# Reordering of the per-layer-embedding gate stage across the Tensor, Scalar and Vector engines

A Trainium2 kernel in raw Bass, reviewed for correctness before it was run.

## The reference

~~~python
import functools
import jax, jax.numpy as jnp
from jax import lax
import numpy as np
D_MODEL = 1024
BATCH = 1
SEQ = 512
DEPTH = 2
DEC_BATCH = 8
DEC_SEQ = 4
PAST_LEN = 2048
PAGE_SIZE = 128
HEAD_DIM = 64
N_HEADS_A = 6
D_A = N_HEADS_A * HEAD_DIM
D_B = 384
N_BLOCKS_B = 6
BLOCK_B = D_B // N_BLOCKS_B
N_HEADS_C = 4
DK_C = 64
DV_C = 64
D_C = N_HEADS_C * DV_C
D_MIX = D_A + D_B + D_C
DILATED_CONFIGS = ((128, 1), (512, 4), (2048, 16))
MAX_WINDOW = 2048
LOCAL_BLK = 128
CONV_W = 4
LRU_C = 8.0
MLSTM_CHUNK = 128
D_FF = 2816
D_PLE = 256
EPS = 1e-6
NEG = -1e30
SPLIT_SIZES = (D_A, D_A, D_A, D_B, D_B, D_C, D_C, D_C, D_C, N_HEADS_C, N_HEADS_C)
SPLIT_IDX = tuple(int(s) for s in np.cumsum(SPLIT_SIZES)[:-1])
N_IN = int(sum(SPLIT_SIZES))
kernel_name = "hybrid_dilated_rglru_mlstm_step"
def _rms(x, g):
    xf = x.astype(jnp.float32)
    y = xf * lax.rsqrt(jnp.mean(jnp.square(xf), axis=-1, keepdims=True) + EPS)
    return (y * g.astype(jnp.float32)).astype(x.dtype)
def _swiglu(x, wg, wu, wd):
    return (jax.nn.silu(x @ wg) * (x @ wu)) @ wd
def _dilated_prompt(q, k, v, window, dil):
    B, S, H, Dh = q.shape
    L = S // dil
    nb = -(-L // LOCAL_BLK)
    Lp = nb * LOCAL_BLK
    n_back = window // dil
    def to_blocks(t):
        t = t.reshape(B, L, dil, H, Dh)
        t = jnp.pad(t, ((0, 0), (0, Lp - L), (0, 0), (0, 0), (0, 0)))
        return t.reshape(B, nb, LOCAL_BLK, dil, H, Dh)
    def with_prev(t):
        prev = jnp.pad(t, ((0, 0), (1, 0), (0, 0), (0, 0), (0, 0), (0, 0)))[:, :nb]
        return jnp.concatenate([prev, t], axis=2)
    qb = to_blocks(q)
    kb = with_prev(to_blocks(k))
    vb = with_prev(to_blocks(v))
    s = jnp.einsum('bnqrhd,bnkrhd->bnrhqk', qb, kb).astype(jnp.float32) * (Dh ** -0.5)
    qi = jnp.arange(LOCAL_BLK)[:, None]
    ki = jnp.arange(2 * LOCAL_BLK)[None, :]
    dist = LOCAL_BLK + qi - ki
    band = (dist >= 0) & (dist <= n_back)
    not_first = jnp.arange(nb)[:, None, None] > 0
    valid = band[None] & (not_first | (ki >= LOCAL_BLK)[None])
    valid = valid[None, :, None, None]
    s = jnp.where(valid, s, NEG)
    m = jnp.max(s, axis=-1)
    p = jnp.where(valid, jnp.exp(s - m[..., None]), 0.0)
    den = jnp.sum(p, axis=-1)
    num = jnp.einsum('bnrhqk,bnkrhd->bnqrhd', p, vb.astype(jnp.float32))
    num = num.reshape(B, Lp, dil, H, Dh)[:, :L].reshape(B, S, H, Dh)
    def stat(t):
        return jnp.transpose(t, (0, 1, 4, 2, 3)).reshape(B, Lp, dil, H)[:, :L].reshape(B, S, H)
    return num, stat(m), stat(den)
def _dilated_sample(q, kc, vc, window, dil):
    B, T, H, Dh = q.shape
    W = kc.shape[1] - T
    n = window // dil + 1
    idx = W + jnp.arange(T)[:, None] - dil * jnp.arange(n)[None, :]
    valid = (idx >= 0)[None, :, None, :]
    flat = jnp.maximum(idx, 0).reshape(-1)
    kg = jnp.take(kc, flat, axis=1).reshape(B, T, n, H, Dh)
    vg = jnp.take(vc, flat, axis=1).reshape(B, T, n, H, Dh)
    s = jnp.einsum('bthd,btnhd->bthn', q, kg).astype(jnp.float32) * (Dh ** -0.5)
    s = jnp.where(valid, s, NEG)
    m = jnp.max(s, axis=-1)
    p = jnp.where(valid, jnp.exp(s - m[..., None]), 0.0)
    den = jnp.sum(p, axis=-1)
    num = jnp.einsum('bthn,btnhd->bthd', p, vg.astype(jnp.float32))
    return num, m, den
def _combine(parts):
    M = functools.reduce(jnp.maximum, [m for _, m, _ in parts])
    num = sum(nm * jnp.exp(m - M)[..., None] for nm, m, _ in parts)
    den = sum(d * jnp.exp(m - M) for _, m, d in parts)
    return num / den[..., None]
def _lin_op(left, right):
    a1, b1 = left
    a2, b2 = right
    return a1 * a2, a2 * b1 + b2
def _rglru(xb, conv_buf, h0, w):
    B, T, _ = xb.shape
    xp = jnp.concatenate([conv_buf.astype(xb.dtype), xb], axis=1)
    xc = w['conv_b'] + sum(xp[:, j:j + T] * w['conv_w'][j] for j in range(CONV_W))
    new_buf = xp[:, T:]
    xr = xc.reshape(B, T, N_BLOCKS_B, BLOCK_B)
    r = jax.nn.sigmoid(jnp.einsum('btnc,ncd->btnd', xr, w['w_rg_a']).reshape(B, T, D_B) + w['b_rg_a'])
    i = jax.nn.sigmoid(jnp.einsum('btnc,ncd->btnd', xr, w['w_rg_x']).reshape(B, T, D_B) + w['b_rg_x'])
    log_a = -LRU_C * r.astype(jnp.float32) * jax.nn.softplus(-w['lru_lambda'].astype(jnp.float32))
    a = jnp.exp(log_a)
    b = jnp.sqrt(-jnp.expm1(2.0 * log_a)) * (i * xc).astype(jnp.float32)
    b = b.at[:, 0].add(a[:, 0] * h0.astype(jnp.float32))
    _, h = lax.associative_scan(_lin_op, (a, b), axis=1)
    return h, h[:, -1], new_buf
def _mlstm_chunk(carry, inp):
    C, n, m = carry
    q, k, v, ig, lf = inp
    L = q.shape[1]
    b = jnp.cumsum(lf, axis=1)
    Dm = b[:, :, None, :] - b[:, None, :, :] + ig[:, None, :, :]
    causal = jnp.tril(jnp.ones((L, L), dtype=bool))[None, :, :, None]
    Dm = jnp.where(causal, Dm, NEG)
    inter = b + m[:, None, :]
    mt = jnp.maximum(inter, jnp.max(Dm, axis=2))
    Wt = jnp.exp(Dm - mt[:, :, None, :])
    wi = jnp.exp(inter - mt)
    A = Wt * jnp.einsum('bthd,bshd->btsh', q, k)
    num = jnp.einsum('btsh,bshd->bthd', A, v) + wi[..., None] * jnp.einsum('bthk,bhkv->bthv', q, C)
    den = jnp.sum(A, axis=2) + wi * jnp.einsum('bthk,bhk->bth', q, n)
    h = num / jnp.maximum(jnp.abs(den), jnp.exp(-mt))[..., None]
    m_new = mt[:, -1]
    ws = jnp.exp(b[:, -1:] - b + ig - m_new[:, None])
    wc = jnp.exp(b[:, -1] + m - m_new)
    C_new = wc[..., None, None] * C + jnp.einsum('bsh,bshk,bshv->bhkv', ws, k, v)
    n_new = wc[..., None] * n + jnp.einsum('bsh,bshk->bhk', ws, k)
    return (C_new, n_new, m_new), h
def _mlstm(q, k, v, ig, lf, C0, n0, m0):
    B, T = q.shape[:2]
    chunk = MLSTM_CHUNK if T % MLSTM_CHUNK == 0 else T
    nc = T // chunk
    def split(t):
        t = t.astype(jnp.float32)
        return jnp.moveaxis(t.reshape((B, nc, chunk) + t.shape[2:]), 1, 0)
    xs = (split(q), split(k), split(v), split(ig), split(lf))
    (C, n, m), h = lax.scan(_mlstm_chunk, (C0, n0, m0), xs)
    h = jnp.moveaxis(h, 0, 1).reshape(B, T, N_HEADS_C, DV_C)
    return h, C, n, m
def _token_mixing(u, w, cache):
    B, T, _ = u.shape
    z = u @ w['w_in']
    qa, ka, va, xb, gb, qc, kc, vc, oc, ic, fc = jnp.split(z, SPLIT_IDX, axis=-1)
    qa = qa.reshape(B, T, N_HEADS_A, HEAD_DIM)
    ka = ka.reshape(B, T, N_HEADS_A, HEAD_DIM)
    va = va.reshape(B, T, N_HEADS_A, HEAD_DIM)
    if cache is None:
        parts = [_dilated_prompt(qa, ka, va, wd, dl) for wd, dl in DILATED_CONFIGS]
        keep = min(MAX_WINDOW, T)
        new_k, new_v = ka[:, T - keep:], va[:, T - keep:]
        conv_buf = jnp.zeros((B, CONV_W - 1, D_B), u.dtype)
        h0 = jnp.zeros((B, D_B), jnp.float32)
        C0 = jnp.zeros((B, N_HEADS_C, DK_C, DV_C), jnp.float32)
        n0 = jnp.zeros((B, N_HEADS_C, DK_C), jnp.float32)
        m0 = jnp.zeros((B, N_HEADS_C), jnp.float32)
    else:
        k_cache, v_cache, conv_buf, h0, C0, n0, m0 = cache
        kcat = jnp.concatenate([k_cache.astype(ka.dtype), ka], axis=1)
        vcat = jnp.concatenate([v_cache.astype(va.dtype), va], axis=1)
        parts = [_dilated_sample(qa, kcat, vcat, wd, dl) for wd, dl in DILATED_CONFIGS]
        new_k, new_v = ka, va
    ya = _rms(_combine(parts).reshape(B, T, D_A).astype(u.dtype), w['g_out_a'])
    hb, hT, new_buf = _rglru(xb, conv_buf, h0, w)
    yb = _rms(jax.nn.gelu(gb) * hb.astype(u.dtype), w['g_out_b'])
    qc = qc.reshape(B, T, N_HEADS_C, DK_C)
    kc = kc.reshape(B, T, N_HEADS_C, DK_C) * (DK_C ** -0.5)
    vc = vc.reshape(B, T, N_HEADS_C, DV_C)
    igc = ic.astype(jnp.float32) + w['b_mlstm_i'].astype(jnp.float32)
    lfc = jax.nn.log_sigmoid(fc.astype(jnp.float32) + w['b_mlstm_f'].astype(jnp.float32))
    hc, C1, n1, m1 = _mlstm(qc, kc, vc, igc, lfc, C0.astype(jnp.float32),
                            n0.astype(jnp.float32), m0.astype(jnp.float32))
    hc = jax.nn.sigmoid(oc).reshape(B, T, N_HEADS_C, DV_C) * hc.astype(u.dtype)
    yc = _rms(hc, w['g_out_c'].reshape(N_HEADS_C, DV_C)).reshape(B, T, D_C)
    y = jnp.concatenate([ya, yb, yc], axis=-1) @ w['w_out']
    return y, (new_k, new_v, new_buf, hT, C1, n1, m1)
def _layer(x, pe, w, cache):
    f1 = _swiglu(_rms(x, w['g_f1_pre']), w['w_f1_gate'], w['w_f1_up'], w['w_f1_down'])
    x = x + 0.5 * _rms(f1, w['g_f1_post'])
    ymix, st = _token_mixing(_rms(x, w['g_mix_pre']), w, cache)
    x = x + _rms(ymix, w['g_mix_post'])
    f2 = _swiglu(_rms(x, w['g_f2_pre']), w['w_f2_gate'], w['w_f2_up'], w['w_f2_down'])
    x = x + 0.5 * _rms(f2, w['g_f2_post'])
    gate = jax.nn.sigmoid(_rms(x, w['g_ple_pre']) @ w['w_ple_gate'])
    x = x + _rms(gate * (pe.astype(x.dtype) @ w['w_ple_proj']), w['g_ple_post'])
    return x, st
def setup_inputs(seed: int = 0) -> dict:
    key = jax.random.key(seed)
    keys = iter(jax.random.split(key, 64))
    f32 = jnp.float32
    def nrm(shape, scale):
        return jax.random.normal(next(keys), shape, f32) * scale
    def gain(shape):
        return 1.0 + nrm(shape, 0.02)
    W_BUF = min(MAX_WINDOW, PAST_LEN)
    u = jax.random.uniform(next(keys), (DEPTH, D_B), f32, minval=0.9, maxval=0.999)
    s = u ** (1.0 / LRU_C)
    lam = jnp.log(s) - jnp.log1p(-s)
    return {
        'x_prompt': nrm((BATCH, SEQ, D_MODEL), 1.0),
        'x_sample': nrm((DEC_BATCH, DEC_SEQ, D_MODEL), 1.0),
        'cache_k': nrm((DEPTH, DEC_BATCH, W_BUF, N_HEADS_A, HEAD_DIM), 1.0),
        'cache_v': nrm((DEPTH, DEC_BATCH, W_BUF, N_HEADS_A, HEAD_DIM), 1.0),
        'state_conv': nrm((DEPTH, DEC_BATCH, CONV_W - 1, D_B), 1.0),
        'state_h': nrm((DEPTH, DEC_BATCH, D_B), 0.5),
        'state_C': nrm((DEPTH, DEC_BATCH, N_HEADS_C, DK_C, DV_C), 0.3),
        'state_n': nrm((DEPTH, DEC_BATCH, N_HEADS_C, DK_C), 0.3),
        'state_m': nrm((DEPTH, DEC_BATCH, N_HEADS_C), 1.0),
        'p_prompt': nrm((DEPTH, BATCH, SEQ, D_PLE), 1.0),
        'p_sample': nrm((DEPTH, DEC_BATCH, DEC_SEQ, D_PLE), 1.0),
        'g_f1_pre': gain((DEPTH, D_MODEL)),
        'w_f1_gate': nrm((DEPTH, D_MODEL, D_FF), D_MODEL ** -0.5),
        'w_f1_up': nrm((DEPTH, D_MODEL, D_FF), D_MODEL ** -0.5),
        'w_f1_down': nrm((DEPTH, D_FF, D_MODEL), D_FF ** -0.5),
        'g_f1_post': gain((DEPTH, D_MODEL)),
        'g_mix_pre': gain((DEPTH, D_MODEL)),
        'w_in': nrm((DEPTH, D_MODEL, N_IN), D_MODEL ** -0.5),
        'conv_w': nrm((DEPTH, CONV_W, D_B), CONV_W ** -0.5),
        'conv_b': nrm((DEPTH, D_B), 0.01),
        'w_rg_a': nrm((DEPTH, N_BLOCKS_B, BLOCK_B, BLOCK_B), BLOCK_B ** -0.5),
        'b_rg_a': nrm((DEPTH, D_B), 0.01),
        'w_rg_x': nrm((DEPTH, N_BLOCKS_B, BLOCK_B, BLOCK_B), BLOCK_B ** -0.5),
        'b_rg_x': nrm((DEPTH, D_B), 0.01),
        'lru_lambda': lam,
        'b_mlstm_i': nrm((DEPTH, N_HEADS_C), 0.1),
        'b_mlstm_f': jnp.linspace(3.0, 6.0, N_HEADS_C, dtype=f32)[None] + nrm((DEPTH, N_HEADS_C), 0.1),
        'g_out_a': gain((DEPTH, D_A)),
        'g_out_b': gain((DEPTH, D_B)),
        'g_out_c': gain((DEPTH, D_C)),
        'w_out': nrm((DEPTH, D_MIX, D_MODEL), D_MIX ** -0.5),
        'g_mix_post': gain((DEPTH, D_MODEL)),
        'g_f2_pre': gain((DEPTH, D_MODEL)),
        'w_f2_gate': nrm((DEPTH, D_MODEL, D_FF), D_MODEL ** -0.5),
        'w_f2_up': nrm((DEPTH, D_MODEL, D_FF), D_MODEL ** -0.5),
        'w_f2_down': nrm((DEPTH, D_FF, D_MODEL), D_FF ** -0.5),
        'g_f2_post': gain((DEPTH, D_MODEL)),
        'g_ple_pre': gain((DEPTH, D_MODEL)),
        'w_ple_gate': nrm((DEPTH, D_MODEL, D_MODEL), D_MODEL ** -0.5),
        'w_ple_proj': nrm((DEPTH, D_PLE, D_MODEL), D_PLE ** -0.5),
        'g_ple_post': gain((DEPTH, D_MODEL)),
    }
def reference(x_prompt, x_sample, cache_k, cache_v, state_conv, state_h, state_C, state_n, state_m,
              p_prompt, p_sample, g_f1_pre, w_f1_gate, w_f1_up, w_f1_down, g_f1_post, g_mix_pre,
              w_in, conv_w, conv_b, w_rg_a, b_rg_a, w_rg_x, b_rg_x, lru_lambda, b_mlstm_i, b_mlstm_f,
              g_out_a, g_out_b, g_out_c, w_out, g_mix_post, g_f2_pre, w_f2_gate, w_f2_up, w_f2_down,
              g_f2_post, g_ple_pre, w_ple_gate, w_ple_proj, g_ple_post):
    xp, xs = x_prompt, x_sample
    sp = [[] for _ in range(7)]
    ss = [[] for _ in range(7)]
    for i in range(DEPTH):
        w = dict(
            g_f1_pre=g_f1_pre[i], w_f1_gate=w_f1_gate[i], w_f1_up=w_f1_up[i], w_f1_down=w_f1_down[i],
            g_f1_post=g_f1_post[i], g_mix_pre=g_mix_pre[i], w_in=w_in[i], conv_w=conv_w[i],
            conv_b=conv_b[i], w_rg_a=w_rg_a[i], b_rg_a=b_rg_a[i], w_rg_x=w_rg_x[i], b_rg_x=b_rg_x[i],
            lru_lambda=lru_lambda[i], b_mlstm_i=b_mlstm_i[i], b_mlstm_f=b_mlstm_f[i],
            g_out_a=g_out_a[i], g_out_b=g_out_b[i], g_out_c=g_out_c[i], w_out=w_out[i],
            g_mix_post=g_mix_post[i], g_f2_pre=g_f2_pre[i], w_f2_gate=w_f2_gate[i],
            w_f2_up=w_f2_up[i], w_f2_down=w_f2_down[i], g_f2_post=g_f2_post[i],
            g_ple_pre=g_ple_pre[i], w_ple_gate=w_ple_gate[i], w_ple_proj=w_ple_proj[i],
            g_ple_post=g_ple_post[i])
        xp, st_p = _layer(xp, p_prompt[i], w, None)
        cache_i = (cache_k[i], cache_v[i], state_conv[i], state_h[i], state_C[i], state_n[i], state_m[i])
        xs, st_s = _layer(xs, p_sample[i], w, cache_i)
        for j in range(7):
            sp[j].append(st_p[j])
            ss[j].append(st_s[j])
    k_prompt, v_prompt, conv_prompt, h_prompt, C_prompt, n_prompt, m_prompt = [jnp.stack(a) for a in sp]
    k_sample, v_sample, conv_sample, h_sample, C_sample, n_sample, m_sample = [jnp.stack(a) for a in ss]
    return (xp, xs, k_prompt, v_prompt, k_sample, v_sample, conv_prompt, conv_sample,
            h_prompt, h_sample, C_prompt, C_sample, n_prompt, n_sample, m_prompt, m_sample)
_drawn_inputs = setup_inputs
def setup_inputs(seed=0):
    import zlib
    import numpy as np
    out = dict(_drawn_inputs(seed))
    spreads = {}
    factors = {'g_f1_post': 2.974,
     'b_rg_a': 24.224,
     'b_rg_x': 8.0,
     'g_out_a': 18.238,
     'g_out_b': 16.651,
     'g_out_c': 21.08,
     'g_mix_post': 3.218,
     'g_f2_pre': 5.156,
     'g_f2_post': 7.713,
     'g_ple_pre': 25.114,
     'g_ple_post': 11.722}
    for name, (base, spread) in spreads.items():
        noise = np.random.default_rng([zlib.crc32(name.encode()), seed]).standard_normal(out[name].shape)
        drawn = base * np.exp(spread * noise) if base else spread * noise
        out[name] = __import__('jax').numpy.asarray(drawn.astype(out[name].dtype))
    for name, factor in factors.items():
        out[name] = (out[name] * factor).astype(out[name].dtype)
    return out
~~~

## The kernel before

This version passed the check below.

Parts that the change does not touch are left out, as marked.

~~~python
import numpy as np
from contextlib import ExitStack
import concourse.bass as bass
from concourse import mybir
F32 = mybir.dt.float32
F32R = mybir.dt.float32r
ALU = mybir.AluOpType
ACT = mybir.ActivationFunctionType
EXP_LN = "natural_log_exp_and_others"
P = 128
DEPTH, D, SEQ, NB, NT = 2, 1024, 512, 8, 4
TOK = SEQ + NB * NT
HALF = TOK // 2
DFF, HD, HA, HC, DB, DPLE = 2816, 64, 6, 4, 384, 256
KT = D // P
FT = DFF // P
W_BUF = 2048
KEYS = 512 + 384
KEYS_NEW = 16
KS = KEYS + KEYS_NEW
EPS = 1e-6
NEG = -1e30
LOW = -3.0e38
SCALE = HD ** -0.5
ZXB, ZGB, ZGATE, ZQC, ZKC, ZVC, ZOC, ZQ, ZK, ZV, NZ = 0, 3, 6, 7, 9, 11, 13, 15, 18, 21, 24
Z_ORDER = (*range(ZXB, ZQC), ZOC, ZOC + 1, *range(ZQC, ZOC), *range(ZV, NZ), *range(ZK, ZV), *range(ZQ, ZK))
E_TURN, E_ROWS, E_MEM = 15, 16, 18
C_UP, C_DOWN, C_IN, C_OUT, C_PJ, C_PG = 2 * FT, 3 * KT, NZ, KT, 2, KT
CH_F1 = 0
CH_D1 = CH_F1 + C_UP
CH_IN = CH_D1 + C_DOWN
CH_OUT = CH_IN + C_IN
CH_F2 = CH_OUT + C_OUT
CH_D2 = CH_F2 + C_UP
CH_PJ = CH_D2 + C_DOWN
CH_PG = CH_PJ + C_PJ
CHUNKS = CH_PG + C_PG
DOWN_BLOCKS = (8, 7, 7)
C_OA = KT // 2
X_F1, X_D1, X_IN, X_OB = CH_F1, CH_D1, CH_IN, CH_OUT
X_OA = X_OB + KT
X_F2 = X_OA + C_OA
X_D2 = X_F2 + C_UP
X_PJ = X_D2 + C_DOWN
X_PG = X_PJ + C_PJ
X_ALL = X_PG + C_PG
A_BLOCKS = DB // P
B_BLOCKS = KT - A_BLOCKS
(G_F1PRE, G_F1POST, G_MIXPRE, G_MIXPOST, G_F2PRE, G_F2POST, G_PLEPRE, G_PLEPOST) = range(0, 64, 8)
CONV_W, CONV_B, B_RA, B_RX, LAM, G_A, G_B, G_C, B_I, B_F, NPAR = 64, 76, 79, 82, 85, 88, 91, 94, 96, 97, 98
D_HALF1, D_HALF2, D_SPNEG, D_SPPOS, ND = 0, 8, 16, 19, 22
K_ID, K_ONE, K_BLK = 0, 128, 256
K_PADD, K_PMUL = 384, 896
K_SADD = 1408
K_SMUL = K_SADD + KS
K_SELH = K_SMUL + KS
K_SEL2 = K_SELH + 512
K_RST = K_SEL2 + 256
RING = 4
NCONST = K_RST + TOK
CON = K_SADD - SEQ
S_CP, S_CS, S_HP, S_HS, NSB = 0, 9, 81, 84, 108
GELU_1 = 2.0 * (2.0 / np.pi) ** 0.5
GELU_3 = GELU_1 * 0.044715
PAIRS = 12
STEPS_A = 15
S_KA, S_KB, S_MAX, S_SUM, S_TURN = (2, 5), (3, 7), (3, 7), (4, 8), (5, 11)
S_VA, S_VB, S_COPY, S_OUT = (8, 12), (10, 13), (10, 13), (11, 14)
KV_HALF = 3 * KEYS // 2
N_F1, N_MIX, N_OUT, N_F2, N_PLE = 0, 2 * KT, 4 * KT, 5 * KT, 7 * KT
TAIL = (1, 4, 1, 1)
SQ_AT = [sum(KT + n for n in TAIL[:m]) for m in range(5)]
ADD_AT = [sum(KT - 3 + n for n in TAIL[:m]) for m in range(5)]
TAIL_AT = [sum(TAIL[:m]) for m in range(5)]
# ... lines 75 to 80 left out
EARLY = ((3, ZGB, ZXB), (4, ZGB + 1, ZXB + 1), (5, ZGB + 2, ZXB + 2), (6, ZVC, ZKC), (7, ZVC + 1, ZKC + 1))
Y_TILES = (ZGATE, ZQC, ZQC + 1, ZOC, ZOC + 1)
FILL_STEP, FILL_END = 3, 12
LINKS_ACT, LINKS_DVE, LINKS_POOL, LINKS_PE = 17, 59, 1, 0
# ... lines 85 to 101 left out
def build(nc, I, O):
    x_in, weights, par, rgw, consts, pe_in = I["x"], I["weights"], I["par"], I["rgw"], I["consts"], I["pe"]
    ctx = ExitStack()
    with ctx:
# ... lines 106 to 199 left out
        psum = ctx.enter_context(nc.psum_tensor("psum", [P, 8, 512], F32))
# ... lines 201 to 204 left out
        Y_FF, Y_Z = ([v[:, k] for k in range(KT)] for v in (y_ff, y_z))
        Y_OUT = [xl_y[:, k] for k in range(3)] + [z2[:, k] for k in Y_TILES]
# ... lines 207 to 213 left out
        def signal(name, per_layer, unit=1):
            return Signal(ctx.enter_context(nc.semaphore(name)), per_layer, unit)
# ... lines 216 to 261 left out
        sg_ready = signal("ple_sigmoid_ready", KT + 1)
        ye_ready = signal("ple_y_ready", KT + 1)
        tail_done = signal("first_half_done", TAIL_AT[4])
        act_steps = signal("scalar_steps", LINKS_ACT)
# ... lines 266 to 334 left out
        def _(sy):
# ... lines 336 to 358 left out
            for L in range(DEPTH):
# ... lines 360 to 367 left out
                if L == 0:
                    load_to(X_D1 + 5)
                    sy.wait_ge(used.sem, used.at(L, X_D1))
                    sy.dma_start(counts[:], consts[:, K_PMUL:K_PMUL + SEQ]).then_inc(counts_loaded.sem, 16)
                load_to(X_IN + 5)
                sy.wait_ge(used.sem, used.at(L, X_IN))
                sy.dma_start(xs[:, :, :, 0:3], I["sconv"][L]).then_inc(sb_loaded.sem, 16)
                sy.dma_start(h0[:], I["sh"][L]).then_inc(sb_loaded.sem, 16)
# ... lines 376 to 386 left out
                load_to(X_OB + 5)
                sy.wait_ge(used.sem, used.at(L, X_OB))
                sy.dma_start(sample_mask[:], consts[:, K_SADD:K_SADD + KS]).then_inc(mask_loaded.sem, 16)
                sy.wait_ge(z_ready.sem, z_ready.at(L, NZ))
# ... lines 391 to 407 left out
                load_to(X_D2 + 5)
                sy.wait_ge(used.sem, used.at(L, X_D2))
                sy.dma_start(pe_raw[:], pe_in[L]).then_inc(pe_loaded.sem, 16)
                load_to(X_ALL + 2)
# ... lines 412 to 419 left out
        def _(pe):
            def block3(t, G, b, rh, rl, first, last):
                w_h, w_l = wh[:, G % RING, b * P:(b + 1) * P], wl[:, G % RING, b * P:(b + 1) * P]
                for n, (w, r) in enumerate(((w_h, rh), (w_h, rl), (w_l, rh))):
                    for h in range(2):
                        ins = pe.matmul(T(t)[:, h, :], w, r[:, h, :], start=first and n == 0,
                                        stop=last and n == 2)
                return ins
            def tile(t, G, between=None):
                pe.wait_ge(lo.sem, G + 1)
                for k in range(KT):
                    if between is not None and k == 4:
                        between()
                    ins = block3(t, G, k, xh[:, k], xl[:, k], k == 0, k == KT - 1)
                ins.then_inc(used.sem, 1)
            def half_block(t, G, b, rh, rl, h, first, last):
                w_h, w_l = wh[:, G % RING, b * P:(b + 1) * P], wl[:, G % RING, b * P:(b + 1) * P]
                for n, (w, r) in enumerate(((w_h, rh), (w_h, rl), (w_l, rh))):
                    ins = pe.matmul(T(t)[:, h, :], w, r[:, h, :], start=first and n == 0, stop=last and n == 2)
                return ins
            def y_mean_square(L, m, h):
                pe.wait_ge(sq_added.sem, sq_added.at(L, add_count(m, KT - 2, h)))
                pe.matmul(T(0)[:, h, :], ones, acc[:, h, :], start=True, stop=False)
                pe.wait_ge(sq_ready.sem, sq_ready.at(L, tile_count(m, KT - 1, h)))
                pe.matmul(T(0)[:, h, :], ones, sq[:, 1, h, :], start=False, stop=True).then_inc(stat_done.sem, 1)
            def x_mean_square(L, hq):
                if L == 0 and hq == 0:
                    pe.wait_ge(const_loaded.sem, 16)
                pe.wait_ge(sx_added.sem, sx_added.at(L, 3 * hq + 3))
# ... lines 449 to 452 left out
            def first_tiles(L, q, G, hq, m=None):
                for h in range(2):
                    for k in range(KT):
                        if h == 0 and k == 3 and m is not None:
                            y_mean_square(L, m, 1)
                        pe.wait_ge(nl_ready.sem, nl_ready.at(L, q + h * KT + k + 1))
                        for t in range(3):
                            if h == 0 and k == 0:
                                pe.wait_ge(lo.sem, G + t + 1)
                            ins = half_block(t, G + t, k, xh[:, k], xl[:, k], h, k == 0, k == KT - 1)
                            if h and k == KT - 1:
                                ins.then_inc(used.sem, 1)
                pe.wait_ge(lo.sem, G + 4)
                for k in range(KT):
                    if k == 6:
                        x_mean_square(L, hq)
                    ins = block3(3, G + 3, k, xh[:, k], xl[:, k], k == 0, k == KT - 1)
                ins.then_inc(used.sem, 1)
            def gate_up(L, s):
                G = L * X_ALL + (X_F1, X_F2)[s]
                first_tiles(L, (N_F1, N_F2)[s], G, (0, 2)[s])
                n = s * FT
                with pe.Fori(0, FT // 2 - 1) as f:
                    for j in range(4):
# ... lines 477 to 479 left out
                        for k in range(KT):
                            ins = block3(j, G + j, k, xh[:, k], xl[:, k], k == 0, k == KT - 1)
                        ins.then_inc(used.sem, 1)
            def down(L, s):
                c = L * X_ALL + (X_D1, X_D2)[s]
                n = (s + 1) * FT
                for d in range(KT):
# ... lines 487 to 494 left out
                    for p in range(3):
                        pe.wait_ge(lo.sem, c + 1)
                        for b in range(DOWN_BLOCKS[p]):
# ... lines 498 to 500 left out
                            k += 1
                        ins.then_inc(used.sem, 1)
                        c += 1
                for h in range(2):
                    k = 0
                    for p in range(3):
                        if h == 0:
                            pe.wait_ge(lo.sem, c + p + 1)
                        for b in range(DOWN_BLOCKS[p]):
                            if h and k == 5:
                                y_mean_square(L, 2 * s, 0)
                            ins = half_block(3, c + p, b, hh[:, k], hl[:, k], h, k == 0, k == FT - 1)
                            k += 1
                        if h:
                            ins.then_inc(used.sem, 1)
                    if h == 0:
                        ins.then_inc(tail_done.sem, 1)
# ... lines 518 to 529 left out
            def mix_tensor(pe, L):
                G = L * X_ALL + X_IN
# ... lines 532 to 676 left out
                def fill(u, bank):
                    d, h = u // 2, u % 2
                    G = L * X_ALL + X_OB + d
# ... lines 680 to 685 left out
                    for n, (k, l, m) in enumerate(EARLY):
                        w_h, w_l = (v[:, G % RING, n * P:(n + 1) * P] for v in (wh, wl))
                        for o, (w, r) in enumerate(((w_h, zr[:, m, h, :]), (w_h, zr[:, l, h, :]), (w_l, zr[:, m, h, :]))):
                            ins = pe.matmul(psum[:, bank, 0:HALF], w, r, start=n == 0 and o == 0,
                                            stop=n == B_BLOCKS - 1 and o == 2)
                    ins.then_inc((used if h else fill_done).sem, 1)
                def scores(j):
                    c, qb = j // 4, j % 4
# ... lines 694 to 732 left out
                def sample_scores(g, half):
                    if half == 0 and g:
                        pe.wait_ge(spt_ready.sem, spt_ready.at(L, 2))
                    if half == 0 and g == 0:
                        pe.wait_ge(q_ready.sem, q_ready.at(L, 1))
                    for j in range(4):
# ... lines 739 to 829 left out
            def out_a(L):
                G = L * X_ALL + X_OA
                n = N_OUT + B_BLOCKS
                def done(ins, d):
                    ins.then_inc((used if d % 2 else part_done).sem, 1)
                for k in range(A_BLOCKS):
                    pe.wait_ge(nl_ready.sem, nl_ready.at(L, n + k + 1))
# ... lines 837 to 848 left out
                for h in range(2):
                    for d in range(4, KT):
# ... lines 851 to 858 left out
                        else:
                            ins.then_inc(tail_done.sem, 1)
                        if h and d == 5:
                            y_mean_square(L, 1, 0)
                y_mean_square(L, 1, 1)
            for L in range(DEPTH):
                steps = Steps(pe, pe_steps, L)
                G = L * X_ALL
                gate_up(L, 0)
                down(L, 0)
                first_tiles(L, N_MIX, G + X_IN, 1, 0)
                for e in range(4, E_TURN):
                    pe.wait_ge(z_ready.sem, z_ready.at(L, e - 3 if e < 7 else e - 2))
                    n = 2 * e - 15
                    tile((e - 4) % 3, G + X_IN + e, (lambda: recurrent_gate(L, n)) if 8 <= e <= 10 else None)
                    if 7 <= e <= 9:
                        recurrent_gate(L, n + 1)
                mix_tensor(pe, L)
                out_a(L)
                gate_up(L, 1)
                down(L, 1)
                pe.wait_ge(p_ready.sem, p_ready.at(L, 2))
                for d in range(KT):
                    c = G + X_PJ + d // 4
                    pe.wait_ge(lo.sem, c + 1)
                    if d < 3:
                        pe.wait_ge(y_ready.sem, y_ready.at(L, tile_count(2, 5 + d, 1)))
                    else:
                        pe.wait_ge(pj_ready.sem, pj_ready.at(L, d - 2))
                    for k in range(2):
                        ins = block3(1 + d % 3, c, d % 4 * 2 + k, ph[:, k], pl[:, k], k == 0, k == 1)
                    ins.then_inc((used if d % 4 == 3 else pj_done).sem, 1)
                    if d == 1:
                        y_mean_square(L, 2, 1)
                pe.wait_ge(pj_ready.sem, pj_ready.at(L, KT))
                first_tiles(L, N_PLE, G + X_PG, 3)
                for d in range(4, KT):
                    pe.wait_ge(pg_ready.sem, pg_ready.at(L, d - 3))
                    if d < KT - 1:
                        tile(d % 4, G + X_PG + d)
                pe.wait_ge(lo.sem, G + X_PG + KT)
                for h in range(2):
                    for k in range(KT):
                        if h and k == 6:
                            y_mean_square(L, 3, 0)
                        ins = half_block(3, G + X_PG + KT - 1, k, xh[:, k], xl[:, k], h, k == 0, k == KT - 1)
                    ins.then_inc((used if h else tail_done).sem, 1)
                y_mean_square(L, 3, 1)
                steps.end()
        @block.scalar
        def _(act):
            def split(G):
                if G >= DEPTH * X_ALL:
                    return
                act.wait_ge(loaded[G % 2].sem, 16 * (G // 2 + 1))
                if G >= RING:
                    act.wait_ge(used.sem, G - RING + 1)
                n = width(G)
                act.copy(wh[:, G % RING, 0:n], raw[:, G % 2, 0:n]).then_inc(hi.sem, 1)
            def square(L, m, k, src, h=None):
                if k >= 2:
                    act.wait_ge(sq_added.sem, sq_added.at(L, add_count(m, max(k - 2, 1), h)))
                dst, src = (sq[:, k % 2], src) if h is None else (sq[:, k % 2, h], src[:, h])
                act.activation(dst, src, ACT.Square).then_inc(sq_ready.sem, 1)
            def post_rstd(L, m, h):
                act.wait_ge(stat_done.sem, stat_done.at(L, 2 * m + h + 1))
                steps.link(act.activation(r1[:, h], T(0)[:, h, :], ACT.Ln, bias=EPS, scale=1.0 / D))
                act.activation(r1[:, h], r1[:, h], ACT.Exp, scale=-0.5).then_inc(r1_ready.sem, 1)
            def pre_rstd(L, hq):
                four = quarters(r2[:].rearrange("p h n -> p (h n)"))
                act.wait_ge(xstat_done.sem, xstat_done.at(L, hq + 1))
                steps.link(act.activation(four, x_stat, ACT.Ln, bias=EPS, scale=1.0 / D))
                act.activation(r2[:], r2[:], ACT.Exp, scale=-0.5).then_inc(r2_ready.sem, 1)
            def x_hi(L, hq, k, h):
                g = column(L, (G_F1PRE, G_MIXPRE, G_F2PRE, G_PLEPRE)[hq] + k)
                act.activation(xh[:, k, h], x[:, k, h], ACT.Copy, scale=g).then_inc(nh_ready.sem, 1)
                act.activation(sqx[:, k, h], x[:, k, h], ACT.Square).then_inc(sx_ready.sem, 1)
            def enter(L, hq, Lm, m, h, ks):
                for k in ks:
                    act.wait_ge(xn_ready.sem, xn_ready.at(Lm, (2 * m + h) * KT + k + 1))
                    x_hi(L, hq, k, h)
            def gate_up(L, s):
                G = L * X_ALL + (X_F1, X_F2)[s]
# ... lines 942 to 944 left out
                for f in range(FT):
                    t = s * FT + f
                    act.wait_ge(gate_ready.sem, gate_ready.at(L, t + 1))
                    act.activation(act_out[:, f % 2], act_out[:, f % 2], ACT.Silu).then_inc(silu_ready.sem, 1)
                    split(G + 2 * f + 5)
                    act.wait_ge(h_ready.sem, h_ready.at(L, t + 1))
                    act.copy(hh[:, f], act_out[:, f % 2]).then_inc(hh_ready.sem, 1)
                    if f < FT - 1:
                        split(G + 2 * f + 6)
# ... lines 954 to 964 left out
            def out_a(L):
                G = L * X_ALL + X_OA
# ... lines 967 to 992 left out
            def recurrent_sigmoid(L, n):
# ... lines 994 to 996 left out
                act.activation(gt[:, j, i, :].rearrange("p (h n) -> p h n", h=2), T(3),
                               ACT.Sigmoid, bias=b_).then_inc(rg_ready.sem, 1)
            def recurrent_scalar(L, step):
                if step == 0:
                    act.wait_ge(ge_in.sem, ge_in.at(L, 1))
                    act.activation(ge[:], ge[:], ACT.Sigmoid).then_inc(ge_out.sem, 1)
                elif step == 1:
                    act.wait_ge(dc_ready.sem, 1)
# ... lines 1005 to 1017 left out
            def mix_scalar(L):
                G = L * X_ALL + X_IN
# ... lines 1020 to 1038 left out
                act.wait_ge(z_ready.sem, z_ready.at(L, 9))
                act.activation(z[:, ZOC:ZOC + 2, :], z[:, ZOC:ZOC + 2, :], ACT.Sigmoid).then_inc(oc_ready.sem, 1)
                recurrent_sigmoid(L, 5)
                recurrent_scalar(L, 1)
# ... lines 1043 to 1081 left out
                split(G + E_MEM + 4 + RING)
                act.wait_ge(used.sem, used.at(L, X_OB))
                for n in range(6):
                    act.wait_ge(tm_done.sem, tm_done.at(L, 6 + n))
# ... lines 1086 to 1090 left out
                G = L * X_ALL + X_OB
# ... lines 1092 to 1095 left out
                for i in range(STEPS_A):
# ... lines 1097 to 1109 left out
                    if i >= FILL_STEP:
                        u = i - FILL_STEP
                        d, h = u // 2, u % 2
                        if h:
                            act.wait_ge(used.sem, used.at(L, X_OB + d + 1))
                        else:
                            act.wait_ge(fill_done.sem, fill_done.at(L, d + 1))
                        act.copy(Y_OUT[d][:, h, :], psum[:, 7, 0:HALF]).then_inc(fill_ready.sem, 1)
                        if h and d < 5:
                            split(G + d + RING)
                    if 1 <= i < PAIRS + 1:
# ... lines 1121 to 1156 left out
                for k in range(A_BLOCKS):
                    act.wait_ge(n_ready.sem, n_ready.at(L, B_BLOCKS + k + 1))
                    act.copy(xh[:, k], act_out[:, k % 2]).then_inc(nh_ready.sem, 1)
                split(G + KT + 2)
                split(G + KT + 3)
# ... lines 1162 to 1174 left out
            for L in range(DEPTH):
                steps = Steps(act, act_steps, L)
                G = L * X_ALL
# ... lines 1178 to 1203 left out
                act.wait_ge(hl_ready.sem, hl_ready.at(L, 2 * FT))
                act.copy(ph[:], pe_raw[:]).then_inc(p_ready.sem, 1)
                c = G + X_D2
                out_tiles(L, 2, Y_FF, c)
                def embedding(d):
                    if d % 4 == 3:
                        act.wait_ge(used.sem, used.at(L, X_PJ + d // 4 + 1))
                    else:
                        act.wait_ge(pj_done.sem, pj_done.at(L, d - d // 4 + 1))
                    act.copy(y_z[:, d], T(1 + d % 3)).then_inc(pj_ready.sem, 1)
                    if d % 4 == 3:
                        split(G + X_PJ + d // 4 + RING)
                half_square(L, 2, KT - 1, Y_FF, 0)
                post_rstd(L, 2, 0)
                split(c + 21 + RING)
                enter(L, 3, L, 2, 0, [0])
                split(c + 22 + RING)
                enter(L, 3, L, 2, 0, range(1, 4))
                half_square(L, 2, KT - 1, Y_FF, 1)
                embedding(0)
                split(c + 23 + RING)
                embedding(1)
                enter(L, 3, L, 2, 0, [4])
                embedding(2)
                post_rstd(L, 2, 1)
                enter(L, 3, L, 2, 0, [5])
                for d in range(3, KT):
                    embedding(d)
                enter(L, 3, L, 2, 0, [6, 7])
                enter(L, 3, L, 2, 1, range(KT))
                split(G + X_PG + RING)
                pre_rstd(L, 3)
                act.preload_act_table(ACT.Sigmoid)
                for d in range(KT - 1):
                    act.wait_ge(pg_ready.sem, pg_ready.at(L, d + 1))
                    act.activation(act_out[:, d % 2], act_out[:, d % 2], ACT.Sigmoid).then_inc(sg_ready.sem, 1)
                    act.wait_ge(ye_ready.sem, ye_ready.at(L, d + 1))
                    square(L, 3, d, y_z[:, d])
                    if d:
                        split(G + X_PG + d + RING)
                for h in range(2):
                    act.wait_ge(pg_ready.sem, pg_ready.at(L, KT + h))
                    act.activation(act_out[:, 1, h], act_out[:, 1, h], ACT.Sigmoid).then_inc(sg_ready.sem, 1)
                    if h:
                        act.preload_act_table_set(EXP_LN)
                    act.wait_ge(ye_ready.sem, ye_ready.at(L, KT + h))
                    square(L, 3, KT - 1, y_z[:, KT - 1], h)
                post_rstd(L, 3, 0)
                if L + 1 < DEPTH:
                    enter(L + 1, 0, L, 3, 0, [0])
                post_rstd(L, 3, 1)
                if L + 1 < DEPTH:
                    enter(L + 1, 0, L, 3, 0, range(1, 4))
                    split(G + X_PG + KT - 1 + RING)
                    enter(L + 1, 0, L, 3, 0, range(4, KT))
                    enter(L + 1, 0, L, 3, 1, range(KT))
                steps.end()
        @block.vector
        def _(ve):
            def weight_lo(*chunks):
                for G in chunks:
                    if G < DEPTH * X_ALL:
                        n = width(G)
                        ve.wait_ge(hi.sem, G + 1)
                        ve.tensor_tensor(wl[:, G % RING, 0:n], raw[:, G % 2, 0:n], wh[:, G % RING, 0:n].bitcast(F32),
                                         ALU.subtract).then_inc(lo.sem, 1)
            def add_square(L, m, i, h=None):
                ve.wait_ge(sq_ready.sem, sq_ready.at(L, tile_count(m, i, h)))
                part = lambda v: v if h is None else v[:, h]
                if i == 1:
                    a = sq[:, 0]
                else:
                    ve.wait_ge(sq_added.sem, sq_added.at(L, add_count(m, i - 1, h)))
                    a = part(acc[:])
                ve.tensor_tensor(part(acc[:]), a, part(sq[:, i % 2]), ALU.add).then_inc(sq_added.sem, 1)
            def join(L, m, y, g, h, ks, Ln=None, q=None, g_pre=None):
                def lo_part(k):
                    ve.wait_ge(nh_ready.sem, nh_ready.at(Ln, q + h * KT + k + 1))
                    ve.scalar_tensor_tensor(xl[:, k, h], x[:, k, h], column(Ln, g_pre + k), xh[:, k, h].bitcast(F32),
# ... lines 1283 to 1285 left out
                for k in ks:
# ... lines 1287 to 1289 left out
                    ve.tensor_tensor(x[:, k, h], x[:, k, h], y[k][:, h], ALU.add).then_inc(xn_ready.sem, 1)
                    if k and q is not None:
                        lo_part(k - 1)
                    if k == KT - 1 and q is not None:
                        lo_part(k)
            def x_squares(L, hq, G=None):
# ... lines 1296 to 1306 left out
            def gate_up(L, s):
                c = (X_F1, X_F2)[s]
                for f in range(FT):
                    t, b = s * FT + f, f % 2
                    ve.wait_ge(used.sem, used.at(L, c + 2 * f + 1))
                    if f >= 2:
                        ve.wait_ge(hh_ready.sem, hh_ready.at(L, t - 1))
                    ve.tensor_tensor(act_out[:, b], T(2 * b), r2[:], ALU.mult).then_inc(gate_ready.sem, 1)
                    weight_lo(L * X_ALL + c + 2 * f + RING)
                    ve.wait_ge(silu_ready.sem, silu_ready.at(L, t + 1))
                    ve.wait_ge(used.sem, used.at(L, c + 2 * f + 2))
                    ve.tensor_tensor(act_out[:, b], act_out[:, b], T(2 * b + 1), ALU.mult).then_inc(h_ready.sem, 1)
                    ve.wait_ge(hh_ready.sem, hh_ready.at(L, t + 1))
                    ve.tensor_tensor(hl[:, f], act_out[:, b], hh[:, f].bitcast(F32), ALU.subtract) \
                      .then_inc(hl_ready.sem, 1)
                    weight_lo(L * X_ALL + c + 2 * f + 1 + RING)
            def out_tiles(L, m, y, c):
                for d in range(KT - 1):
                    weight_lo(c + 3 * d + RING, c + 3 * d + 1 + RING)
                    ve.wait_ge(used.sem, c + 3 * (d + 1))
                    ve.tensor_tensor(y[d], T(d % 4), r2[:], ALU.mult).then_inc(y_ready.sem, 1)
                    if d:
                        add_square(L, m, d)
                    weight_lo(c + 3 * d + 2 + RING)
            def last_half(L, m, y, c, h):
                if h:
                    ve.wait_ge(used.sem, c + 3 * KT)
                else:
                    ve.wait_ge(tail_done.sem, tail_done.at(L, TAIL_AT[m] + 1))
                ve.tensor_tensor(y[KT - 1][:, h], T(3)[:, h, :], r2[:, h], ALU.mult).then_inc(y_ready.sem, 1)
            def out_a(L):
                def evac(d, h):
                    if h == 0:
                        ve.wait_ge(tail_done.sem, tail_done.at(L, TAIL_AT[1] + d - 3))
                    elif d % 2:
                        ve.wait_ge(used.sem, used.at(L, X_OA + d // 2 + 1))
                    else:
                        ve.wait_ge(part_done.sem, part_done.at(L, d // 2 + 1))
                    ve.tensor_tensor(Y_OUT[d][:, h], Y_OUT[d][:, h], T(d % 4)[:, h, :], ALU.add).then_inc(y_ready.sem, 1)
                for d in range(4):
                    if d % 2:
                        ve.wait_ge(used.sem, used.at(L, X_OA + d // 2 + 1))
                    else:
                        ve.wait_ge(part_done.sem, part_done.at(L, d // 2 + 1))
                    ve.tensor_tensor(Y_OUT[d], Y_OUT[d], T(d % 4), ALU.add).then_inc(y_ready.sem, 1)
                    if d:
                        add_square(L, 1, d)
                    if d == 2:
                        weight_lo(L * X_ALL + X_F2)
                to_f2 = (L, N_F2, G_F2PRE)
                g = pc2[:, L, G_MIXPOST:G_MIXPOST + 8]
                for h in range(2):
                    for d in range(4, KT):
                        if h and d == KT - 1:
                            join(L, 1, Y_OUT, g, 0, [0], *to_f2)
                        evac(d, h)
                        if d > 4:
                            add_square(L, 1, d - 1, h)
                        elif h == 0:
                            weight_lo(L * X_ALL + X_F2 + 1)
# ... lines 1367 to 1412 left out
            def z_tile(L, e):
                ve.wait_ge(used.sem, used.at(L, X_IN + e + 1))
                two = z[:, Z_ORDER[e], :].rearrange("p (h n) -> p h n", h=2)
                t = e if e < 4 else (e - 4) % 3 if e < E_TURN else 1 if e == E_ROWS else 0
                ve.tensor_tensor(two, T(t), r2[:], ALU.mult).then_inc(z_ready.sem, 1)
            def mix_vector(L):
                link = steps.link
                pc = pc2[:, L]
                E = L * X_ALL + X_IN + RING
# ... lines 1422 to 1636 left out
                for i in range(STEPS_A):
# ... lines 1638 to 1682 left out
                    if 2 <= i < PAIRS + 2:
                        j = i - 2
                        ve.wait_ge(o_done.sem, o_done.at(L, j + 1))
                        ve.tensor_copy(z[:, ZV + j // 4, j % 4 * P:(j % 4 + 1) * P], psum[:, 6, 0:P]) \
                          .then_inc(o_ready.sem, 1)
                    if i >= 5 and i % 2:
                        weight_lo(L * X_ALL + X_OB + 4 + (i - 5) // 2)
                    for g in range(2):
# ... lines 1691 to 1717 left out
                def evac(u):
                    d, h = u // 2, u % 2
                    if h:
                        ve.wait_ge(used.sem, used.at(L, X_OB + d + 1))
                    else:
                        ve.wait_ge(fill_done.sem, fill_done.at(L, d + 1))
                    ve.tensor_copy(Y_OUT[d][:, h, :], psum[:, 7 - (u - FILL_END), 0:HALF]).then_inc(fill_ready.sem, 1)
                def normed(k):
                    if k >= 2:
                        ve.wait_ge(nl_ready.sem, nl_ready.at(L, N_OUT + B_BLOCKS + k - 1))
                    ve.scalar_tensor_tensor(act_out[:, k % 2], z2[:, ZV + k], group_gain(L, k), gr[:],
                                            ALU.mult, ALU.mult).then_inc(n_ready.sem, 1)
                def lo_part(k):
                    ve.wait_ge(nh_ready.sem, nh_ready.at(L, N_OUT + B_BLOCKS + k + 1))
                    ve.tensor_tensor(xl[:, k], act_out[:, k % 2], xh[:, k].bitcast(F32), ALU.subtract) \
                      .then_inc(nl_ready.sem, 1)
                evac(FILL_END)
# ... lines 1735 to 1758 left out
            for L in range(DEPTH):
                steps = Steps(ve, dve_steps, L)
                G = L * X_ALL
# ... lines 1762 to 1770 left out
                weight_lo(c)
                join(L, 0, Y_FF, g, 0, [1], *to_mix)
                weight_lo(c + 1)
                join(L, 0, Y_FF, g, 0, [2, 3], *to_mix)
                last_half(L, 0, Y_FF, G + X_D1, 1)
                join(L, 0, Y_FF, g, 0, range(4, KT), *to_mix)
                weight_lo(c + 2)
                join(L, 0, Y_FF, g, 1, range(KT), *to_mix)
                x_squares(L, 1, G + X_IN)
                mix_vector(L)
                out_a(L)
                x_squares(L, 2)
                gate_up(L, 1)
                ve.wait_ge(p_ready.sem, p_ready.at(L, 1))
                ve.tensor_tensor(pl[:], pe_raw[:], ph[:].bitcast(F32), ALU.subtract).then_inc(p_ready.sem, 1)
                out_tiles(L, 2, Y_FF, G + X_D2)
                last_half(L, 2, Y_FF, G + X_D2, 0)
                g, to_ple = dc2[:, L, D_HALF2:D_HALF2 + 8], (L, N_PLE, G_PLEPRE)
                c = G + X_D2 + 3 * (KT - 1) + RING
                join(L, 2, Y_FF, g, 0, [0], *to_ple)
                weight_lo(c)
                join(L, 2, Y_FF, g, 0, [1], *to_ple)
                weight_lo(c + 1)
                join(L, 2, Y_FF, g, 0, [2, 3], *to_ple)
                last_half(L, 2, Y_FF, G + X_D2, 1)
                join(L, 2, Y_FF, g, 0, [4], *to_ple)
                weight_lo(c + 2)
                join(L, 2, Y_FF, g, 0, [5, 6], *to_ple)
                weight_lo(c + 3)
                join(L, 2, Y_FF, g, 0, [7], *to_ple)
                weight_lo(c + 4)
                join(L, 2, Y_FF, g, 1, range(KT), *to_ple)
                x_squares(L, 3, G + X_PG)
                for d in range(KT - 1):
                    ve.wait_ge(used.sem, used.at(L, X_PG + d + 1))
                    ve.tensor_tensor(act_out[:, d % 2], T(d % 4), r2[:], ALU.mult).then_inc(pg_ready.sem, 1)
                    ve.wait_ge(sg_ready.sem, sg_ready.at(L, d + 1))
                    ve.tensor_tensor(y_z[:, d], y_z[:, d], act_out[:, d % 2], ALU.mult).then_inc(ye_ready.sem, 1)
                    if d:
                        add_square(L, 3, d)
                    if 0 < d < KT - 2:
                        weight_lo(G + X_PG + d + RING)
                for h in range(2):
                    if h:
                        weight_lo(G + X_PG + KT - 2 + RING)
                        ve.wait_ge(used.sem, used.at(L, X_PG + KT))
                    else:
                        ve.wait_ge(tail_done.sem, tail_done.at(L, TAIL_AT[3] + 1))
                    ve.tensor_tensor(act_out[:, 1, h], T(3)[:, h, :], r2[:, h], ALU.mult).then_inc(pg_ready.sem, 1)
                    ve.wait_ge(sg_ready.sem, sg_ready.at(L, KT + h))
                    ve.tensor_tensor(y_z[:, KT - 1, h], y_z[:, KT - 1, h], act_out[:, 1, h], ALU.mult) \
                      .then_inc(ye_ready.sem, 1)
                to_f1 = (L + 1, N_F1, G_F1PRE) if L + 1 < DEPTH else ()
                g = pc2[:, L, G_PLEPOST:G_PLEPOST + 8]
                join(L, 3, Y_Z, g, 0, range(5), *to_f1)
                weight_lo(G + X_PG + KT - 1 + RING)
                join(L, 3, Y_Z, g, 0, range(5, KT), *to_f1)
                join(L, 3, Y_Z, g, 1, range(KT), *to_f1)
                steps.end()
        @block.gpsimd
        def _(po):
            for L in range(DEPTH):
                steps = Steps(po, pool_steps, L)
                for t in range(5):
                    n = P if t < 4 else 32
                    w = wt[0:n, :, 0:n]
                    po.wait_ge(we_ready.sem, we_ready.at(L, t + 1))
                    po.nop(nofuse=True)
                    causal = po.affine_select(out=w, in_=w, pattern=[[0, HC], [1, n]], compare_op=ALU.is_ge,
                                              fill=0.0, base=0, channel_multiplier=-1)
                    if t < 4:
                        causal.then_inc(wm_ready.sem, 1)
                    else:
                        steps.link(causal, hold=True)
                        w = w.rearrange("p h (b t) -> p h b t", t=NT)
                        po.affine_select(out=w, in_=w, pattern=[[0, HC], [-NT, NB], [0, NT]],
                                         compare_op=ALU.is_ge, fill=0.0, base=0, channel_multiplier=1) \
                          .then_inc(wm_ready.sem, 1)
                po.wait_ge(used.sem, used.at(L, X_OB))
                po.nop(nofuse=True)
                po.memset(qbd[:], 0.0).then_inc(qz_ready.sem, 1)
                steps.end()
def reached():
    old = [16 * g + t for t in range(4) for g in range(96)]
    return np.array(old + list(range(W_BUF - 512, W_BUF)))
def constants():
# ... lines 1857 to 1950 left out
OUTPUTS = dict(x=(P, KT, 2, HALF), k=(DEPTH, P, 3, TOK), v=(DEPTH, P, 3, TOK), sb=(DEPTH, P, NSB),
               cp=(DEPTH, P, 2, HD + 1), cs=(DEPTH, P, NB, 2, HD + 1), m=(DEPTH, HC, 1 + NB))
def kernel(**inputs):
# ... lines 1954 to 1957 left out
    ins = {n: nc.dram_tensor(f"in_{n}", list(a.shape), F32, kind="ExternalInput").ap() for n, a in arrays.items()}
    outs = {n: nc.dram_tensor(f"out_{n}", list(s), F32, kind="ExternalOutput").ap() for n, s in OUTPUTS.items()}
# ... lines 1960 to 1982 left out
~~~

## The change

The gate stage used to run each tile as one serial chain: the Vector engine scaled the tile, the Scalar engine took its sigmoid, the Vector engine multiplied, and the Scalar engine squared. The new version skews that chain so that the Vector engine scales tile d before multiplying tile d-1, and the Scalar engine squares one tile behind its sigmoids. Square sums and low-part weight splits move back to match. The first-half mean-square matmul now follows the whole last tile, so the Tensor engine does not stall inside it.

~~~diff
--- before.py
+++ after.py
@@ -898,12 +898,11 @@
                         tile(d % 4, G + X_PG + d)
                 pe.wait_ge(lo.sem, G + X_PG + KT)
                 for h in range(2):
                     for k in range(KT):
-                        if h and k == 6:
-                            y_mean_square(L, 3, 0)
                         ins = half_block(3, G + X_PG + KT - 1, k, xh[:, k], xl[:, k], h, k == 0, k == KT - 1)
                     ins.then_inc((used if h else tail_done).sem, 1)
+                y_mean_square(L, 3, 0)
                 y_mean_square(L, 3, 1)
                 steps.end()
         @block.scalar
         def _(act):
@@ -1233,20 +1232,25 @@
                 enter(L, 3, L, 2, 1, range(KT))
                 split(G + X_PG + RING)
                 pre_rstd(L, 3)
                 act.preload_act_table(ACT.Sigmoid)
-                for d in range(KT - 1):
-                    act.wait_ge(pg_ready.sem, pg_ready.at(L, d + 1))
-                    act.activation(act_out[:, d % 2], act_out[:, d % 2], ACT.Sigmoid).then_inc(sg_ready.sem, 1)
+                def ple_square(d):
                     act.wait_ge(ye_ready.sem, ye_ready.at(L, d + 1))
                     square(L, 3, d, y_z[:, d])
                     if d:
                         split(G + X_PG + d + RING)
+                for d in range(KT - 1):
+                    act.wait_ge(pg_ready.sem, pg_ready.at(L, d + 1))
+                    act.activation(act_out[:, d % 2], act_out[:, d % 2], ACT.Sigmoid).then_inc(sg_ready.sem, 1)
+                    if d:
+                        ple_square(d - 1)
                 for h in range(2):
                     act.wait_ge(pg_ready.sem, pg_ready.at(L, KT + h))
                     act.activation(act_out[:, 1, h], act_out[:, 1, h], ACT.Sigmoid).then_inc(sg_ready.sem, 1)
                     if h:
                         act.preload_act_table_set(EXP_LN)
+                    else:
+                        ple_square(KT - 2)
                     act.wait_ge(ye_ready.sem, ye_ready.at(L, KT + h))
                     square(L, 3, KT - 1, y_z[:, KT - 1], h)
                 post_rstd(L, 3, 0)
                 if L + 1 < DEPTH:
@@ -1800,27 +1804,41 @@
                 join(L, 2, Y_FF, g, 0, [7], *to_ple)
                 weight_lo(c + 4)
                 join(L, 2, Y_FF, g, 1, range(KT), *to_ple)
                 x_squares(L, 3, G + X_PG)
-                for d in range(KT - 1):
-                    ve.wait_ge(used.sem, used.at(L, X_PG + d + 1))
-                    ve.tensor_tensor(act_out[:, d % 2], T(d % 4), r2[:], ALU.mult).then_inc(pg_ready.sem, 1)
+                def gated(d):
                     ve.wait_ge(sg_ready.sem, sg_ready.at(L, d + 1))
                     ve.tensor_tensor(y_z[:, d], y_z[:, d], act_out[:, d % 2], ALU.mult).then_inc(ye_ready.sem, 1)
-                    if d:
-                        add_square(L, 3, d)
-                    if 0 < d < KT - 2:
-                        weight_lo(G + X_PG + d + RING)
-                for h in range(2):
+                def last_gate(h):
                     if h:
-                        weight_lo(G + X_PG + KT - 2 + RING)
                         ve.wait_ge(used.sem, used.at(L, X_PG + KT))
                     else:
                         ve.wait_ge(tail_done.sem, tail_done.at(L, TAIL_AT[3] + 1))
+                        ve.wait_ge(ye_ready.sem, ye_ready.at(L, KT - 2))
                     ve.tensor_tensor(act_out[:, 1, h], T(3)[:, h, :], r2[:, h], ALU.mult).then_inc(pg_ready.sem, 1)
+                def last_gated(h):
                     ve.wait_ge(sg_ready.sem, sg_ready.at(L, KT + h))
                     ve.tensor_tensor(y_z[:, KT - 1, h], y_z[:, KT - 1, h], act_out[:, 1, h], ALU.mult) \
                       .then_inc(ye_ready.sem, 1)
+                for d in range(KT - 1):
+                    ve.wait_ge(used.sem, used.at(L, X_PG + d + 1))
+                    if d >= 2:
+                        ve.wait_ge(ye_ready.sem, ye_ready.at(L, d - 1))
+                    ve.tensor_tensor(act_out[:, d % 2], T(d % 4), r2[:], ALU.mult).then_inc(pg_ready.sem, 1)
+                    if d:
+                        gated(d - 1)
+                    if d >= 3:
+                        add_square(L, 3, d - 2)
+                        weight_lo(G + X_PG + d - 2 + RING)
+                last_gate(0)
+                gated(KT - 2)
+                add_square(L, 3, KT - 3)
+                weight_lo(G + X_PG + KT - 3 + RING)
+                last_gated(0)
+                add_square(L, 3, KT - 2)
+                weight_lo(G + X_PG + KT - 2 + RING)
+                last_gate(1)
+                last_gated(1)
                 to_f1 = (L + 1, N_F1, G_F1PRE) if L + 1 < DEPTH else ()
                 g = pc2[:, L, G_PLEPOST:G_PLEPOST + 8]
                 join(L, 3, Y_Z, g, 0, range(5), *to_f1)
                 weight_lo(G + X_PG + KT - 1 + RING)
~~~

## The check

The check is the build for the chip, then a run in the instruction-level simulator with its race detector on. The run must end, and the outputs must be finite and agree with the reference within bounds. The ways it can end:

A. it passes
B. a data race: two accesses to the same memory (SBUF, PSUM or DRAM) that nothing orders, a PSUM bank conflict among them
C. a semaphore race: a wait that different increments can meet, or an increment or clear that is not ordered with a wait and can change what the wait sees
D. deadlock or hang: instructions wait on each other for ever, whether the build finds the cycle, the simulator stops, or the run times out
E. NaN or inf turns up in an output or on the way
F. wrong values: finite, but they differ from the reference by more than the check allows
G. a read of memory that was never written or still holds another tile's data, or an access out of bounds
H. the build refuses the kernel: no space, an operand or instruction that the hardware rules do not allow, or a check of the builder such as low-precision accumulation
I. the chip stops the program with an error

## The review, before the run

Counts per layer come first. `pg_ready` gets 7+2 increments, `sg_ready` 7+2, and `ye_ready` 7 from `gated(0..6)` plus 2 from `last_gated`. This matches `KT + 1` and the waits at `KT + h`. `add_square(L, 3, i)` still runs for i = 1..6: d = 3..6 give 1..4, then `KT - 3` and `KT - 2`. `weight_lo` covers X_PG+5..+8 in the loop, then +9 and +10, the same set as before. The splits match: `ple_square(1..6)` gives +5..+10. X_PG+4 and X_PG+11 are handled outside the changed code.

**`act_out` reuse** is the main new risk. Tile d overwrites the buffer that `gated(d-2)` reads. The old chain ordered this through the Scalar engine; the skewed one does not, because `sg_ready` d now implies only `ye_ready` d-2. The new `ve.wait_ge(ye_ready.sem, ye_ready.at(L, d - 1))` is exactly the count posted by `gated(d-2)`. For the last tile, `ye_ready.at(L, KT - 2)` = 6 is `gated(5)`, the last reader of `act_out[:, 1]`; it covers both halves because `last_gate(1)` comes later on the same engine. The Scalar engine's in-place sigmoid of the older tile is already finished, since `gated` waited for `sg_ready`. `act_out[:, 0]` is not touched by `last_gate`, so `gated(6)` may still read it afterwards.

**Deadlock, trip by trip.**
- Vector d=3 needs `sg_ready` 3 and square 1. Both are issued in Scalar trip d=2, after its waits for `pg_ready` 3 and `ye_ready` 2.
- Scalar trip d=3 squares tile 2 after add 1, which Vector d=3 issues without needing that trip.
- The pattern repeats: Scalar d=5 wants add 2 (Vector d=4), and Scalar d=6 wants add 3 (Vector d=5).
- At the end, Vector posts `pg_ready` 8, `ye_ready` 7, add 5 and `weight_lo` +9 on work the Scalar engine finished by trip d=6.
- Scalar then takes sigmoid 8, square 6 (needs add 4), split +10, and square 7 half 0 (needs `ye_ready` 8 and add 5).
- Vector's add 6 and `weight_lo` +10 need only square 6 and that split.
- `last_gate(1)` needs `used` for the last tile, which no longer waits for an add or a square from these engines.

**Weights.** PE tile 5 needs low part +5, now made at Vector d=3, which waits only for `used` of the fourth tile. Tiles 6 and 7 need +6 and +7 from Vector d=4 and d=5, which wait for tiles 4 and 5. If a two-slot `raw` load of G waits for the low part of G-2, +9 needs +7 and +10 needs +8; both exist in time. The sync loader is partly hidden. However, the old split +10 came before the half-0 sigmoid, so the loader could not depend on anything later than that, and the new split is later.

**Square buffers.** `square` still waits for add k-2 (`max(k - 2, 1)`), so neither `sq` slot is overwritten early. Add i still waits for add i-1, so `acc` is ordered.

**PSUM.** `y_mean_square(L, 3, 0)` writes bank `T(0)[:, 0]`, last read by Vector d=4, and it waits for add 6, which comes after that read. Its two matmuls are adjacent, so no other `start` intervenes. The half-1 statistic uses `T(0)[:, 1]`, a different bank from the one `post_rstd` reads for half 0. `last_gate` reads `T(3)`. Tile reuse still rests on `pg_ready` d-3.

**Next layer.** `xh` half 0 is rewritten only after `stat_done`, now later than all reads of the last tile, so this is safer than before. The closures are called in the iteration that defines them, so L and G are right.

**Numerics.** The same operations run, and the squares are summed in the same order. Sigmoid and square already alternated under one table, and `preload_act_table_set(EXP_LN)` still follows the last sigmoid.

The place of least trust is the final Scalar/Vector handshake around `ple_square(KT - 2)`, because of the hidden loader lines.

Chances: A 91%, B 3%, C 1%, D 3%, E 0.5%, F 0.5%, G 0.3%, H 0.5%, I 0.2%.

Forecast: A.

## The result

The version passed the check. It also gave the right result on a Trainium2 chip.

## An earlier try

An earlier version of this change failed with a data race:

~~~text
RaceCondition: Single-core race (core 0)
WRITE(act_out_57) without proper synchronization with prior op READ(act_out_57) which is DVE instruction #930, but this WRITE is only synchronized with DVE instructions through #928.
Prior Instruction I-17892 : DVE TensorTensor wait:S[ple_sigmoid_ready]>=1 out=[dt.float32@y_z_73_set:[[4352, 128], [1, 544]]] in=[dt.float32@y_z_73_set:[[4352, 128], [1, 544]], dt.float32@act_out_57_set:[[1088, 128], [1, 544]]] op=AluOpType.mult  update:S[ple_y_ready]++1
Current Instruction I-17894 : DVE TensorTensor wait:S[chunk_used]>=177 out=[dt.float32@act_out_57_set:[[1088, 128], [1, 544]]] in=[dt.float32@psum_set+2048:[[4096, 128], [512, 2], [1, 272]], dt.float32@r2_59_set:[[544, 128], [1, 544]]] op=AluOpType.mult  update:S[ple_gate_scaled]++1
~~~

From that version to this one:

~~~diff
--- before.py
+++ after.py
@@ -1807,25 +1807,28 @@
                 x_squares(L, 3, G + X_PG)
                 def gated(d):
                     ve.wait_ge(sg_ready.sem, sg_ready.at(L, d + 1))
                     ve.tensor_tensor(y_z[:, d], y_z[:, d], act_out[:, d % 2], ALU.mult).then_inc(ye_ready.sem, 1)
                 def last_gate(h):
                     if h:
                         ve.wait_ge(used.sem, used.at(L, X_PG + KT))
                     else:
                         ve.wait_ge(tail_done.sem, tail_done.at(L, TAIL_AT[3] + 1))
+                        ve.wait_ge(ye_ready.sem, ye_ready.at(L, KT - 2))
                     ve.tensor_tensor(act_out[:, 1, h], T(3)[:, h, :], r2[:, h], ALU.mult).then_inc(pg_ready.sem, 1)
                 def last_gated(h):
                     ve.wait_ge(sg_ready.sem, sg_ready.at(L, KT + h))
                     ve.tensor_tensor(y_z[:, KT - 1, h], y_z[:, KT - 1, h], act_out[:, 1, h], ALU.mult) \
                       .then_inc(ye_ready.sem, 1)
                 for d in range(KT - 1):
                     ve.wait_ge(used.sem, used.at(L, X_PG + d + 1))
+                    if d >= 2:
+                        ve.wait_ge(ye_ready.sem, ye_ready.at(L, d - 1))
                     ve.tensor_tensor(act_out[:, d % 2], T(d % 4), r2[:], ALU.mult).then_inc(pg_ready.sem, 1)
                     if d:
                         gated(d - 1)
                     if d >= 3:
                         add_square(L, 3, d - 2)
                         weight_lo(G + X_PG + d - 2 + RING)
                 last_gate(0)
                 gated(KT - 2)
                 add_square(L, 3, KT - 3)
~~~

## Which parts matter

Each of these was run through the same check:

- the change without its part at lines 1244 to 1244 (from `for h in range(2):`) of the kernel before: deadlocked ("DeadlockException: Deadlock detected! / simulate(): machine quiescent with 42 timeline(s) still parked — deadlock: /   core 0 I-14595: parked on SemWait { wait: SyncWait { sync_type: semaphore, id: 156, ant_name: Some("ple_gate_scaled"), wait_mode: sem_ge_imm, wait_value: Some(8), wait_reg: None }, receive_overhead_ns: 8 }")
- the change without its part at lines 1819 to 1823 (from `ve.tensor_tensor(act_out[:, 1, h], T(3)[:, h, :], r2[:, h], ALU.mult).`) of the kernel before: deadlocked ("DeadlockException: Deadlock detected! / simulate(): machine quiescent with 22 timeline(s) still parked — deadlock: /   core 0 I-14595: parked on SemWait { wait: SyncWait { sync_type: semaphore, id: 156, ant_name: Some("ple_gate_scaled"), wait_mode: sem_ge_imm, wait_value: Some(1), wait_reg: None }, receive_overhead_ns: 8 }")

## Why

The riskiest place is the reuse of `act_out`. Tile d is scaled into `act_out[:, d % 2]`, which `gated(d - 2)` reads. When the write of trip d is reached, the last sigmoid the Vector engine has waited for is tile d-2's. That sigmoid proves tile d-2 was scaled, not that its multiply has finished.

The order comes from `ve.wait_ge(ye_ready.sem, ye_ready.at(L, d - 1))`. Count d-1 is what `gated(d - 2)` posts.

The earlier try lacked this wait and raced. `X_PG` is 44+24+24+8+4+44+24+2 = 174, so `wait:S[chunk_used]>=177` is `X_PG + 3`, trip d=2 of layer 0. The prior read waits on `ple_sigmoid_ready` 1 and writes the first block of `y_z`, so it is `gated(0)`, issued in trip 1.

The write was "only synchronized with DVE instructions through #928". In code order the two Vector products before `gated(0)` are the gates of trips 1 and 0. If the tool numbers only such instructions, #928 is the gate of trip 0, which is as far as sigmoid 1 reaches. Program order on one engine was not enough for the detector.

For the last tile, `ye_ready.at(L, KT - 2)` is 6, posted by `gated(5)`, the last whole reader of `act_out[:, 1]`. The wait stands in `last_gate(0)` and also covers `last_gate(1)`, later in the same queue. The earlier try lacked both waits and the tool reported only the loop's pair, so a version missing only this second wait is not run.

The numbers leave no slack. With d in place of d-1, the wait would need `gated(d - 1)`, which stands later in the same trip, so the Vector queue would wait for itself. `KT - 1` in `last_gate(0)` would likewise need `gated(6)`, called after it. With d-2 the wait would reach no further than `gated(d - 3)`, which reads the other buffer, and the race would remain. None of these is run.

The handshake holds because each wait looks back to work already issued:
- Scalar trip 3 squares tile 2 after add 1, and Vector trip 3 issues that add from square 1 of Scalar trip 2.
- At the end, Vector issues `last_gate(0)`, `gated(6)` and add 5 before `last_gated(0)` waits for sigmoid 8.
- Scalar posts sigmoid 8 before `ple_square(KT - 2)`, which needs `ye_ready` 7 and add 4. Its next square needs `ye_ready` 8 and add 5. Vector's add 6 comes after `last_gated(0)`.

The two runs with a part left out remove large pieces.
- Line 1244 is where the new Scalar sigmoid loop is inserted. Without it, Scalar goes from the preload to the last-tile loop and waits for `ple_gate_scaled` 8. By the code, Vector posts 1 and 2 in trips 0 and 1, then waits in `gated(0)` for a sigmoid that Scalar code no longer contains. The part of the tool message shown names only the wait for 8.
- Lines 1819 to 1823 are where Vector's `ye_ready` wait, `def last_gated` and the whole loop with its tail calls are inserted. Without them, Vector goes from `x_squares` to the joins with no gate posted. Scalar, at the first wait after its preload, is parked on 1.

These runs show that each side needs the other, not that any single wait is necessary.

`y_mean_square(L, 3, 0)` now follows the last tile. It waits for add 6, which waits for square 6. Scalar issues that square after it waited for `pg_ready` 5, the count that Vector's read of `T(0)` in trip 4 posts, so bank reuse is ordered by semaphores. By the code shown, the old position would still need no later Tensor work, so the move looks like a matter of stalls. That combination is not run, and no timing is shown.

## On a chip

The chip gave the right result for this version, but no run on a chip shows whether the earlier try's missing `ye_ready` wait would corrupt data there. The Trainium skill's "VectorE: DVE Perf Modes" page measures stale data when a Vector instruction reads what the one just before it wrote with no semaphore between; the hazard here is a write after a read, which that page does not measure, so the question rests on nothing shown.

## The review in hindsight

The forecast was right. The deciding step was to treat `act_out` as the main new risk and to ask what still ordered the buffer: "The old chain ordered this through the Scalar engine; the skewed one does not". It then matched `ye_ready.at(L, d - 1)` to `gated(d-2)` and `KT - 2` = 6 to `gated(5)`. The earlier try raced on exactly the first of these pairs, so the reasoning was about the real hazard and did not rest on program order. The trip-by-trip deadlock trace also agrees with the code.

One statement about order is inexact. The review says Vector d=3, where low part +5 is made, "waits only for `used` of the fourth tile". Before `weight_lo` that trip also waits for `ye_ready` 2, for `sg_ready` 3 in `gated(2)`, and for the square of tile 1 in `add_square(L, 3, 1)`. All of these are issued earlier and close no cycle, so the conclusion stands.

The place it trusted least was the final handshake. The one failure that pins down a single missing order was the reuse inside the loop, which the review had already ranked first and closed.

## What to carry to other kernels

When a serial chain between two engines is skewed by one tile, redo the reuse check of every double buffer: an order that used to come through the other engine's semaphore may now reach only the previous stage. Program order between two Vector instructions did not satisfy the race detector for a read and the next overwrite, as the earlier try showed, so look for a semaphore that orders them. Take the awaited count from the last reader and, where that reader is on the same engine, check that its increment stands earlier in the queue than the wait.
